# A change to a kernel

A Trainium2 kernel in Tile for eight cores. Each change is traced through the code before it is run; then its result is given, and at the end why.

## The inputs

From the reference program:

~~~python
D_MODEL = 2048
BATCH = 1
SEQ = 256
DEPTH = 1
GRID_W = 64
NA_HEAD_DIM = 64
NA_WIDTH = D_MODEL // 2
NA_HEADS = NA_WIDTH // NA_HEAD_DIM
NA_WIN_ROWS = 8
NA_WIN_COLS = 16
HG_KEY_DIM = 128
HG_VAL_DIM = 128
HG_WIDTH = D_MODEL // 2
HG_HEADS = HG_WIDTH // HG_VAL_DIM
HG_KEY_WIDTH = HG_HEADS * HG_KEY_DIM
HG_CHUNK = 64
N_BRANCHES = 2
NORM_EPS = 1e-6
IN_COLS = 4 * NA_WIDTH + 3 * HG_KEY_WIDTH + 2 * HG_WIDTH + N_BRANCHES * D_MODEL
kernel_name = "hybrid_natten_hgrn2_gated_merge_encoder"
_drawn_inputs = setup_float32
def setup_float32(seed: int = 0) -> dict:
    key = jax.random.key(0)
    ks = jax.random.split(key, 11)
    f32 = jnp.float32
    nrm = lambda k, s: jax.random.normal(k, s, f32)
    x = nrm(ks[0], (BATCH, SEQ, D_MODEL))
    norm_pre_w = 1.0 + 0.02 * nrm(ks[1], (DEPTH, D_MODEL))
    w_in = nrm(ks[2], (DEPTH, D_MODEL, IN_COLS)) * D_MODEL ** -0.5
    b_gate = 0.02 * nrm(ks[3], (DEPTH, N_BRANCHES * D_MODEL))
    na_rel_bias = 0.1 * nrm(ks[4], (DEPTH, NA_HEADS, 2 * NA_WIN_ROWS - 1, 2 * NA_WIN_COLS - 1))
    hg_lb_logits = 0.5 * nrm(ks[5], (DEPTH + 1, 2, HG_KEY_WIDTH))
    hg_norm_w = 1.0 + 0.02 * nrm(ks[6], (DEPTH, HG_WIDTH))
    w_branch = nrm(ks[7], (DEPTH, NA_WIDTH + HG_WIDTH, D_MODEL)) * NA_WIDTH ** -0.5
    w_out = nrm(ks[8], (DEPTH, D_MODEL, D_MODEL)) * D_MODEL ** -0.5
    norm_post_w = 1.0 + 0.02 * nrm(ks[9], (DEPTH, D_MODEL))
    return {"x": x, "norm_pre_w": norm_pre_w, "w_in": w_in, "b_gate": b_gate,
            "na_rel_bias": na_rel_bias, "hg_lb_logits": hg_lb_logits, "hg_norm_w": hg_norm_w,
            "w_branch": w_branch, "w_out": w_out, "norm_post_w": norm_post_w}
def setup_float32(seed=0):
    import zlib
    import numpy as np
    out = dict(_drawn_inputs(seed))
    spreads = {}
    factors = {'b_gate': 8.0, 'na_rel_bias': 12.269, 'hg_norm_w': 11.446, 'norm_post_w': 11.275}
    for name, (base, spread) in spreads.items():
        noise = np.random.default_rng([zlib.crc32(name.encode()), seed]).standard_normal(out[name].shape)
        drawn = base * np.exp(spread * noise) if base else spread * noise
        out[name] = __import__('jax').numpy.asarray(drawn.astype(out[name].dtype))
    for name, factor in factors.items():
        out[name] = (out[name] * factor).astype(out[name].dtype)
    return out
def setup_inputs():
    return {k: jnp.asarray(v).astype(jnp.bfloat16) for k, v in setup_float32(0).items()}
~~~

## The kernel

This version passes the check below.

~~~python
from contextlib import ExitStack
import concourse.bass as bass
import concourse.tile as tile
from concourse import mybir
BF = mybir.dt.bfloat16
F32 = mybir.dt.float32
I8 = mybir.dt.int8
ACT = mybir.ActivationFunctionType
ALU = mybir.AluOpType
AX = mybir.AxisListType
GROUP = [list(range(8))]
ALL8 = ("core_a", "core_b", "hbm")
T = 256
D = 2048
KC = 16
EPS = 1e-6
CLAMP = -40.0
def input_shard_spec():
    return {
        "na_rel_bias": (None, ALL8, None, None),
        "hg_lb_logits": (None, None, ALL8),
        "hg_norm_w": (None, ALL8),
        "w_branch": (None, None, ALL8),
        "w_out": (None, None, ALL8),
        "norm_post_w": (None, ALL8),
    }
def kernel(tc, ins, outs):
    nc = tc.nc
    V, S, G, PE, SP = nc.vector, nc.scalar, nc.gpsimd, nc.tensor, nc.sync
    x, w_in = ins["x"], ins["w_in"]
    out = outs[0]
    PSUM = bass.MemoryType.PSUM
    with tc.tile_pool(name="sb", bufs=1) as sb, tc.tile_pool(name="wk", bufs=2) as wk, tc.tile_pool(
        name="ps", bufs=4, space=PSUM
    ) as ps, ExitStack() as sched:
        ptx = ExitStack()
        ptp = ptx.enter_context(tc.tile_pool(name="pt", bufs=1, space=PSUM))
        def bank(dt=F32):
            return ps.tile([128, 512 if dt == F32 else 1024], dt, name="bank", tag="bank")
        def gbank():
            return pgp.tile([128, 512], F32, name="gbank", tag="gbank")
        def lbank():
            return plp.tile([128, 512], F32, name="lbank", tag="lbank")
        sched.enter_context(tc.manual_schedule())
        epst = sb.tile([128, 1], F32, name="epst")
        G.memset(epst[:], EPS)
        one1 = sb.tile([128, 1], F32, name="one1")
        G.memset(one1[:], 1.0)
        def rsqrt(dst, src, scale):
            S.activation(out=dst, in_=src, func=ACT.Ln, scale=scale, bias=epst[:, 0:1])
            S.activation(out=dst, in_=dst, func=ACT.Exp, scale=-0.5)
        zz = sb.tile([128, 512], BF, name="zz")
        V.memset(zz[:], 0.0)
        S.preload_act_table_set("natural_log_exp_and_others")
        xs = [sb.tile([128, D], BF, name=f"xs{tt}") for tt in range(2)]
        for tt in range(2):
            SP.dma_start(out=xs[tt][:], in_=x[0, tt * 128 : (tt + 1) * 128, :])
        pid = SP.partition_id()
        vpid = V.partition_id()
        vec = sb.tile([KC + 5, 128], BF, name="vec")
        S.dma_start(out=vec[0:KC, :], in_=ins["norm_pre_w"][0, :].rearrange("(k p) -> k p", p=128))
        S.dma_start(out=vec[KC : KC + 4, :], in_=ins["hg_lb_logits"][:, :, :].rearrange("l d p -> (l d) p"))
        S.dma_start(out=vec[KC + 4 : KC + 5, :], in_=ins["hg_norm_w"][:, :])
        def split(name, n):
            return [sb.tile([128, KC // 2, n], BF, name=f"{name}{h}") for h in range(2)]
        def of(t):
            return lambda k: t[k // 8][:, k % 8, :]
        def load_cols(t, base, parts=(0, 1)):
            n = t[0].shape[2]
            for h in parts:
                SP.dma_start(
                    out=t[h][:],
                    in_=w_in[0, h * 1024 : (h + 1) * 1024, bass.ds(pid * n + base, n)].rearrange("(k p) c -> p k c", p=128),
                )
        def load_full(t, src, order=(0, 1)):
            for h in order:
                SP.dma_start(out=t[h][:], in_=src[0, h * 1024 : (h + 1) * 1024, :].rearrange("(k p) c -> p k c", p=128))
        def hold(*tiles):
            for t in tiles:
                G.memset(t[:, 0, 0:1], 0.0)
        def load_sec(w, base):
            for j in range(4):
                SP.dma_start(
                    out=w[j][:],
                    in_=w_in[0, bass.ds((pid % 2) * 1024, 1024), bass.ds((pid // 2) * 1024 + (base + j * 256), 256)].rearrange("(k p) c -> p k c", p=128),
                )
        (t_hz,) = (split(n, 128) for n in ("w_hz",))
        w_hg = [sb.tile([128, 8, 256], BF, name=f"w_hg{j}") for j in range(4)]
        w_na = [sb.tile([128, 8, 256], BF, name=f"w_na{j}") for j in range(4)]
        t_ga, t_gb = w_hg[0:2], w_hg[2:4]
        t_wb, t_wo = (split(n, 256) for n in ("wb", "wo"))
        w_hz, w_ga, w_gb, wb, wo = (of(t) for t in (t_hz, t_ga, t_gb, t_wb, t_wo))
        load_sec(w_hg, 4096)
        load_sec(w_na, 0)
        ident = sb.tile([128, 128], BF, name="ident")
        G.memset(ident[:], 1.0)
        G.affine_select(out=ident[:], in_=ident[:], pattern=[[-1, 128]], compare_op=ALU.is_equal, fill=0.0, base=0, channel_multiplier=1)
        scs = sb.tile([128, 8], F32, name="scs")
        G.memset(scs[:], 1.0)
        G.memset(scs[:, 0:2], 0.125)
        scl = sb.tile([128, 1], F32, name="scl")
        V.tensor_copy(scl[:], scs[:, bass.ds(vpid, 1)])
        oEa = [sb.tile([128, 8, 128], BF, name=f"oEa{tt}") for tt in range(2)]
        oEb = sb.tile([128, 8, T], BF, name="oEb")
        yE = [[sb.tile([128, 8, 128], BF, name=f"yE{tt}{c}") for c in range(2)] for tt in range(2)]
        zE = [[sb.tile([128, 8, 128], BF, name=f"zE{tt}{n}") for n in range(2)] for tt in range(2)]
        sE = [sb.tile([128, 8, 2], BF, name=f"sE{tt}") for tt in range(2)]
        ra = sb.tile([128, 8, T], BF, name="ra")
        rah = sb.tile([128, 8, T], BF, name="rah")
        bufs = oEa + [oEb] + yE[0] + yE[1] + zE[0] + zE[1] + sE + [ra, rah]
        cc = sched.enter_context(tc.collective(replica_groups=GROUP, shared_outs=[t[:] for t in bufs], sems=len(bufs)))
        used = []
        def gather(dst, src, **pat):
            sem = cc.sems[len(used)]
            used.append(sem)
            inc = cc.remote_dma_broadcast_einops(dst, src, remote_sem=sem, **(pat or {"repeat": "R p f -> S p R f"}))
            cc.wait_inc(sem, inc, acquire=[dst])
        ones = sb.tile([128, 128], BF, name="ones")
        G.memset(ones[:], 1.0)
        onef = sb.tile([128, 128], F32, name="onef")
        G.memset(onef[:], 1.0)
        z16 = sb.tile([128, 2, 2, T], BF, name="z16")
        G.memset(z16[:], 0.0)
        lf1 = sb.tile([128, 2, 32], F32, name="lf1")
        lf2 = sb.tile([128, 2, 32], F32, name="lf2")
        G.memset(lf1[:], 0.0)
        G.memset(lf2[:], 0.0)
        qz = sb.tile([128, 2, T], BF, name="qz")
        G.memset(qz[:], 0.0)
        mf = sb.tile([128, 2, 2, 16], I8, name="mf")
        mb = sb.tile([128, 2, 2, 16], I8, name="mb")
        for m_, sgn in ((mf, 1), (mb, -1)):
            G.memset(m_[:], 1)
            for b in range(4):
                blk = m_[32 * b : 32 * b + 32, :, :, :]
                G.affine_select(out=blk, in_=blk, pattern=[[0, 2], [16 * sgn, 2], [sgn, 16]], compare_op=ALU.is_ge, fill=0.0, base=0, channel_multiplier=-sgn)
                if sgn == 1:
                    G.affine_select(out=blk, in_=blk, pattern=[[0, 2], [-16, 2], [0, 16]], compare_op=ALU.is_ge, fill=0.0, base=0, channel_multiplier=1)
                else:
                    G.affine_select(out=blk, in_=blk, pattern=[[0, 2], [16, 2], [0, 16]], compare_op=ALU.is_ge, fill=0.0, base=15, channel_multiplier=-1)
        flip = sb.tile([128, 128], BF, name="flip")
        G.memset(flip[:], 0.0)
        for p0 in (0, 64):
            G.memset(flip[p0 : p0 + 64, p0 : p0 + 64], 1.0)
            G.affine_select(out=flip[p0 : p0 + 64, p0 : p0 + 64], in_=flip[p0 : p0 + 64, p0 : p0 + 64], pattern=[[1, 64]], compare_op=ALU.is_equal, fill=0.0, base=-63, channel_multiplier=1)
        mk = sb.tile([128, 6, 64], BF, name="mk")
        G.memset(mk[:], 0.0)
        for p0 in (0, 64):
            lo, hi = mk[p0 : p0 + 64, :, 0:48], mk[p0 : p0 + 64, :, 16:64]
            G.affine_select(out=lo, in_=lo, pattern=[[0, 6], [1, 48]], compare_op=ALU.is_ge, fill=-1e30, base=-55, channel_multiplier=1)
            G.affine_select(out=hi, in_=hi, pattern=[[0, 6], [-1, 48]], compare_op=ALU.is_ge, fill=-1e30, base=54, channel_multiplier=-1)
        xT = sb.tile([128, KC, T], BF, name="xT")
        ss = sb.tile([128, 2, 4], F32, name="ss")
        rs = sb.tile([128, 2], F32, name="rs")
        vecf = sb.tile([128, KC + 5], F32, name="vecf")
        npwf = vecf
        pwm = bank()
        for _ in range(6):
            PE.matmul(pwm[:], lhsT=zz[:, 0:128], rhs=zz[:], start=True, stop=True)
        V.memset(ss[:], 0.0)
        junk = [sb.tile([128, D], BF, name=f"junk{tt}") for tt in range(2)]
        def sumsq(tt, j, c0, c1, c2):
            S.activation(out=junk[tt][:, c0:c1], in_=xs[tt][:, c0:c1], func=ACT.Square, accum_out=ss[:, tt, j : j + 1])
            V.scalar_tensor_tensor(out=junk[tt][:, c1:c2], in0=xs[tt][:, c1:c2], scalar=1.0, in1=xs[tt][:, c1:c2], op0=ALU.mult, op1=ALU.mult, accum_out=ss[:, tt, j + 1 : j + 2])
        pnw = bank(BF)
        sumsq(0, 0, 0, 1024, D)
        sumsq(1, 0, 0, 640, 1152)
        pts = [ptp.tile([128, 4, T], BF, name=f"pt{b}") for b in range(4)]
        def xpose(tt, b):
            for kk in range(4):
                k = b * 4 + kk
                PE.transpose(pts[b][:, kk, tt * 128 : tt * 128 + 128], xs[tt][:, k * 128 : (k + 1) * 128], ident[:])
        def xevac_v(b):
            V.tensor_tensor(out=xT[:, b * 4 : b * 4 + 4, :], in0=pts[b][:], in1=vecf[:, b * 4 : b * 4 + 4].unsqueeze(2).to_broadcast([128, 4, T]), op=ALU.mult)
        def xevac_s(b):
            for kk in range(4):
                k = b * 4 + kk
                S.activation(out=xT[:, k, :], in_=pts[b][:, kk, :], func=ACT.Copy, scale=vecf[:, k : k + 1])
        xTh = sb.tile([128, 8, T], BF, name="xTh")
        def xhalf(b):
            V.tensor_copy(xTh[:, b * 4 : b * 4 + 4, :], xT[:, bass.ds((vpid % 2) * 8 + b * 4, 4), :])
        for b in (0, 2, 1, 3):
            xpose(0, b)
        PE.transpose(pnw[:, 0 : KC + 5], vec[:], ident[0 : KC + 5, 0 : KC + 5])
        V.tensor_copy(vecf[:], pnw[:, 0 : KC + 5])
        for b in (0, 2, 1, 3):
            xpose(1, b)
        dl = sb.tile([128, 2, 2], F32, name="dl")
        xevac_v(0)
        xevac_s(2)
        xhalf(0)
        xevac_v(1)
        xevac_s(3)
        xhalf(1)
        sumsq(1, 2, 1152, 1600, D)
        V.tensor_reduce(out=rs[:], in_=ss[:], axis=AX.X, op=ALU.add)
        rsqrt(rs[:], rs[:], 1.0 / D)
        dg = sb.tile([128, 2, 128], F32, name="dg")
        V.tensor_tensor(out=dl[:, 0, :], in0=vecf[:, KC + 2 : KC + 4], in1=vecf[:, KC : KC + 2], op=ALU.subtract)
        V.tensor_tensor(out=dl[:, 1, :], in0=vecf[:, KC : KC + 2], in1=vecf[:, KC + 2 : KC + 4], op=ALU.subtract)
        S.activation(out=dg[:, 0, :], in_=ident[:], func=ACT.Copy, scale=rs[:, 0:1])
        V.tensor_scalar(out=dg[:, 1, :], in0=ident[:], scalar1=rs[:, 1:2], scalar2=None, op0=ALU.mult)
        S.activation(out=dl[:], in_=dl[:], func=ACT.Exp)
        lb2 = sb.tile([128, 2, 2], F32, name="lb2")
        V.tensor_scalar(out=lb2[:], in0=dl[:], scalar1=1.0, scalar2=None, op0=ALU.add)
        V.reciprocal(out=lb2[:], in_=lb2[:])
        lnol = sb.tile([128, 2], F32, name="lnol")
        S.activation(out=lnol[:], in_=lb2[:, 1, :], func=ACT.Ln)
        rrow = sb.tile([128, T], F32, name="rrow")
        def times_rrow(dst, src, n):
            V.tensor_tensor(out=dst, in0=src, in1=bass.AP(tensor=rrow[:].tensor, offset=rrow[:].offset, ap=[list(rrow[:].ap[0]), [0, n], [1, T]]), op=ALU.mult)
        def rrow_mm():
            pr = bank()
            for tt in range(2):
                PE.matmul(pr[:, tt * 128 : tt * 128 + 128], lhsT=onef[:], rhs=dg[:, tt, :], start=True, stop=True)
            S.copy(rrow[:], pr[:, 0:T])
        def projT(dst, w, k0=0, k1=KC):
            for k in range(k0, k1):
                PE.matmul(dst, lhsT=w(k), rhs=xT[:, k, :], start=(k == 0), stop=(k == KC - 1))
        def sec_mm(w, j, rhs, p, ks):
            for k, dd in [(k, dd) for k in ks for dd in range(2)] if ks else [(k, dd) for dd in range(2) for k in range(8)]:
                first, last = (k == ks[0], k == ks[-1]) if ks else (k == 0, k == 7)
                PE.matmul(p[dd], lhsT=w[j][:, k, dd * 128 : dd * 128 + 128], rhs=rhs[:, k, :], start=first, stop=last)
        def two(split=False):
            p = bank()
            return [p[:, 0:T], bank()[:, 0:T] if split else p[:, T : 2 * T]]
        ph = sb.tile([128, 8, T], BF, name="ph")
        xTn = sb.tile([128, 8, T], BF, name="xTn")
        ptx.close()
        plp = sched.enter_context(tc.tile_pool(name="pl", bufs=2, space=PSUM))
        pgp = sched.enter_context(tc.tile_pool(name="pg", bufs=2, space=PSUM))
        for j in range(4):
            p = two(j == 0)
            sec_mm(w_hg, j, xTh, p, list(range(8)) if j == 0 else None)
            if j == 0:
                rrow_mm()
            for dd in range(2):
                times_rrow(ph[:, 2 * j + dd : 2 * j + dd + 1, :], p[dd].unsqueeze(1), 1)
            if j in (0, 1):
                times_rrow(xTn[:, 4 * j : 4 * j + 4, :], xTh[:, 4 * j : 4 * j + 4, :], 4)
        gather(rah[:], ph[:], rearrange="R p s f -> s p R f")
        hold(t_ga[0])
        load_cols(t_ga, 9216)
        NBW = 5 * 31 + 64
        nbx = sb.tile([128, 2, NBW], BF, name="nbx")
        nb = sb.tile([128, 2, 6, 64], BF, name="nb")
        for r in range(2):
            SP.dma_start(
                out=nbx[r * 64 : r * 64 + 64, :, :],
                in_=bass.AP(tensor=ins["na_rel_bias"], offset=(5 - r) * 31 - 48, ap=[[1, 64], [465, 2], [1, NBW]]),
            )
        bg = sb.tile([4, 128], BF, name="bg")
        for b in range(2):
            SP.dma_start(out=bg[2 * b : 2 * b + 2, :], in_=ins["b_gate"][0, bass.ds(pid * 256 + 2048 * b, 256)].rearrange("(c p) -> c p", p=128))
        load_cols(t_gb, 9216 + 2048, (0,))
        qk = sb.tile([128, 3, T], F32, name="qk")
        ZW = 264
        Z = sb.tile([128, 2, ZW], F32, name="Z")
        V.memset(Z[:, :, 0:1], 0.0)
        zt = Z[:]
        fst = [None, None]
        rahs = rah[:].rearrange("p (s m) t -> p s m t", m=2)
        def forget_a(d):
            fl = wk.tile([128, T], F32, name="fl")
            fst[d] = fl
            V.tensor_tensor(out=fl[:], in0=rahs[:, 1 + d, 0, :], in1=rahs[:, 1 + d, 1, :], op=ALU.add)
            V.tensor_scalar(out=fl[:], in0=fl[:], scalar1=CLAMP, scalar2=None, op0=ALU.max)
        def forget_b(d):
            fl = fst[d]
            e = wk.tile([128, T], F32, name="e")
            S.activation(out=e[:], in_=fl[:], func=ACT.Exp, scale=-1.0)
            l1 = wk.tile([128, T], F32, name="l1")
            S.activation(out=l1[:], in_=e[:], func=ACT.Ln, bias=one1[:, 0:1])
            l2 = wk.tile([128, T], F32, name="l2")
            S.activation(out=l2[:], in_=e[:], func=ACT.Ln, scale=lb2[:, 0, d : d + 1], bias=one1[:, 0:1])
            V.tensor_tensor_scan(out=Z[:, d, 1 : 1 + T], data0=l2[:], data1=l1[:], initial=0.0, op0=ALU.add, op1=ALU.subtract)
            G.tensor_tensor(out=fl[:], in0=fl[:], in1=l1[:], op=ALU.add)
            S.activation(out=qk[:, 2 * d, :], in_=fl[:], func=ACT.Exp, scale=-1.0, bias=lnol[:, d : d + 1])
        def zap(off, dims):
            return bass.AP(tensor=zt.tensor, offset=zt.offset + off, ap=[list(zt.ap[0])] + dims)
        def rel(dst, blk, ref):
            n = T // blk
            V.tensor_tensor(
                out=dst.rearrange("p d (n b) -> p d n b", b=blk),
                in0=zap(1, [[ZW - 1, 2], [blk, n], [1, blk]]),
                in1=zap(ref, [[ZW, 2], [blk, n], [0, blk]]),
                op=ALU.subtract)
        lvl, dvs = {}, {}
        def level_a(B):
            dv = sb.tile([128, 2, T], F32, name=f"dv{B}")
            dvs[B] = dv
            rel(dv[:], 2 * B, B)
            dvv = dv[:].rearrange("p d (n h b) -> p (d n) h b", h=2, b=B)
            S.activation(out=dvv[:, :, 0, :], in_=dvv[:, :, 0, :], func=ACT.Exp, scale=-1.0)
            S.activation(out=dvv[:, :, 1, :], in_=dvv[:, :, 1, :], func=ACT.Exp, scale=1.0)
        def level_b(B):
            dv5 = dvs[B][:].rearrange("p d (n h b) -> p d n h b", h=2, b=B)
            q5 = qk[:].rearrange("p d (n h b) -> p d n h b", h=2, b=B)
            if B > 16:
                L = sb.tile([128, 2, T], BF, name=f"L{B}")
                L5 = L[:].rearrange("p d (n h b) -> p d n h b", h=2, b=B)
                V.tensor_tensor(out=L5[:, :, :, 0, :], in0=dv5[:, :, :, 0, :], in1=q5[:, 0:2, :, 0, :], op=ALU.mult)
                G.tensor_tensor(out=L5[:, :, :, 1, :], in0=dv5[:, :, :, 1, :], in1=q5[:, 1:3, :, 1, :], op=ALU.mult)
                lvl[B] = L
            else:
                zv = z16[:].rearrange("p d w (n h b) -> p d w n h b", h=2, b=16)
                for d in range(2):
                    V.tensor_tensor(out=zv[:, d, d, :, 0, :], in0=dv5[:, d, :, 0, :], in1=q5[:, d, :, 0, :], op=ALU.mult)
                    G.tensor_tensor(out=zv[:, d, 1 - d, :, 1, :], in0=dv5[:, d, :, 1, :], in1=q5[:, d + 1, :, 1, :], op=ALU.mult)
        def level_mm(B):
            L = lvl[B]
            for n in range(T // (2 * B)):
                lo, mid, hi = n * 2 * B, n * 2 * B + B, (n + 1) * 2 * B
                for d in range(2):
                    s0, s1 = (lo, mid) if d == 0 else (mid, hi)
                    t0, t1 = (mid, hi) if d == 0 else (lo, mid)
                    PE.matmul(ppv[s0 % 128 : s0 % 128 + B, s0 // 128, t0:t1], lhsT=L[:, d, s0:s1], rhs=L[:, d, t0:t1], start=True, stop=True)
        pa = sb.tile([128, 8, T], BF, name="pa")
        def na_mm(j, engines):
            p = two(j == 3)
            sec_mm(w_na, j, xTn, p, None)
            for dd, e in enumerate(engines):
                if e == "s":
                    S.activation(out=pa[:, 2 * j + dd, :], in_=p[dd], func=ACT.Copy, scale=scl[:, 0:1])
                else:
                    V.tensor_scalar(out=pa[:, 2 * j + dd, :], in0=p[dd], scalar1=scl[:, 0:1], scalar2=None, op0=ALU.mult)
        def turn(dst, r4):
            for kt in range(2):
                for m in range(2):
                    PE.matmul(dst[:, kt * 128 : kt * 128 + 128], lhsT=r4[:, m, kt * 128 : kt * 128 + 128], rhs=ident[:], start=(m == 0), stop=(m == 1))
        gt = sb.tile([128, 2, 2, T], F32, name="gt")
        def gate_mm(pg, c, wg, h):
            for k in range(4 * h, 4 * h + 4):
                PE.matmul(pg[:, 0:T], lhsT=wg(k)[:, c * 128 : c * 128 + 128], rhs=xT[:, k, :], start=(k == 0), stop=(k == KC - 1))
        def gate_pre(b, c, pg):
            V.tensor_tensor(out=gt[:, b, c, :], in0=pg[:, 0:T], in1=rrow[:], op=ALU.mult)
        def gate_tanh(b, c):
            S.activation(out=gt[:, b, c, :], in_=gt[:, b, c, :], func=ACT.Tanh, scale=0.5, bias=bgf[:, 2 * b + c : 2 * b + c + 1])
        na_mm(0, "ss")
        for d in range(2):
            forget_a(d)
        na_mm(1, "vv")
        for d in range(2):
            forget_b(d)
        V.tensor_tensor(out=qk[:, 1, :], in0=rahs[:, 0, 0, :], in1=rahs[:, 0, 1, :], op=ALU.add)
        na_mm(2, "vs")
        level_a(128)
        level_a(64)
        na_mm(3, "sv")
        gather(ra[:], pa[:], rearrange="R p s f -> s p R f")
        hold(t_hz[0])
        load_cols(t_hz, 8192)
        load_cols(t_gb, 9216 + 2048, (1,))
        load_full(t_wb, ins["w_branch"])
        wpost = sb.tile([128, 256], BF, name="wpost")
        SP.dma_start(out=wpost[:], in_=bass.AP(tensor=ins["norm_post_w"], offset=0, ap=[[0, 128], [1, 256]]))
        hv = sb.tile([128, 2, 128], BF, name="hv")
        pv = lbank()
        pp = lbank()
        ppv = pp[:].rearrange("p (a t) -> p a t", t=T)
        turn(pv, rahs[:, 3, :, :])
        level_b(128)
        level_a(32)
        level_b(64)
        level_a(16)
        S.copy(hv[:].rearrange("p k d -> p (k d)"), pv[:, 0:T])
        dm = sb.tile([128, 2, T], F32, name="dm")
        rel(dm[:], 16, 8)
        V.tensor_scalar(out=dm[:], in0=dm[:], scalar1=-80.0, scalar2=80.0, op0=ALU.max, op1=ALU.min)
        ep = sb.tile([128, 2, T], F32, name="ep")
        en = sb.tile([128, 2, T], F32, name="en")
        S.activation(out=ep[:], in_=dm[:], func=ACT.Exp)
        S.activation(out=en[:], in_=dm[:], func=ACT.Exp, scale=-1.0)
        pga = [gbank(), gbank()]
        for c in range(2):
            for h in range(4):
                gate_mm(pga[c], c, w_ga, h)
        for B in (128, 64):
            level_mm(B)
        za = sb.tile([128, T], F32, name="za")
        zb = sb.tile([128, T], F32, name="zb")
        sga = sb.tile([128, T], F32, name="sga")
        sgb = sb.tile([128, T], F32, name="sgb")
        oTb = sb.tile([128, T], BF, name="oTb")
        ras = ra[:].rearrange("p (s m) t -> p s m t", m=2)
        kT = sb.tile([128, T], BF, name="kT")
        def qadd(h):
            hs = slice(h * 64, h * 64 + 64)
            V.tensor_tensor(out=qz[hs, h, :], in0=ras[hs, 0, 0, :], in1=ras[hs, 0, 1, :], op=ALU.add)
        def sigmoid_clamped(dst, z):
            S.activation(out=dst, in_=z, func=ACT.Exp, scale=-1.0)
            S.activation(out=dst, in_=dst, func=ACT.Ln, bias=one1[:, 0:1])
            S.activation(out=dst, in_=dst, func=ACT.Exp, scale=-1.0)
        qadd(0)
        V.tensor_tensor(out=kT[:], in0=ras[:, 1, 0, :], in1=ras[:, 1, 1, :], op=ALU.add)
        qadd(1)
        for h in range(2):
            G.tensor_tensor(
                out=nb[:, h, :, :], in0=bass.AP(tensor=nbx[:].tensor, offset=nbx[:].offset + h * NBW, ap=[list(nbx[:].ap[0]), [31, 6], [1, 64]]),
                in1=mk[:], op=ALU.add)
        level_b(32)
        level_b(16)
        lq = sb.tile([128, 2, T], BF, name="lq")
        lk = sb.tile([128, 2, T], BF, name="lk")
        V.tensor_tensor(out=lq[:, 0, :], in0=ep[:, 0, :], in1=qk[:, 1, :], op=ALU.mult)
        G.tensor_tensor(out=lk[:, 1, :], in0=ep[:, 1, :], in1=qk[:, 2, :], op=ALU.mult)
        V.tensor_tensor(out=lk[:, 0, :], in0=en[:, 0, :], in1=qk[:, 0, :], op=ALU.mult)
        V.tensor_tensor(out=lq[:, 1, :], in0=en[:, 1, :], in1=qk[:, 1, :], op=ALU.mult)
        G.tensor_tensor(out=za[:], in0=ras[:, 3, 0, :], in1=ras[:, 3, 1, :], op=ALU.add)
        G.tensor_scalar(out=za[:], in0=za[:], scalar1=CLAMP, scalar2=None, op0=ALU.max)
        sps, mxs, pes, sms = [], [], [], []
        for qt in range(2):
            sp = bank()
            spv = sp[:].rearrange("p (h t) -> p h t", t=T)
            sps.append(spv)
            for h in range(2):
                PE.matmul(spv[:, h, :], lhsT=qz[:, h, qt * 128 : qt * 128 + 128], rhs=kT[:], start=True, stop=False)
                PE.matmul(spv[:, h, :], lhsT=flip[:], rhs=nb[:, h, 2 - 2 * qt : 6 - 2 * qt, :].rearrange("p j c -> p (j c)"), start=False, stop=True)
            mx = wk.tile([128, 2], F32, name="mx")
            V.tensor_reduce(out=mx[:], in_=spv, axis=AX.X, op=ALU.max, negate=True)
            mxs.append(mx)
            pe = wk.tile([128, 2, T], BF, name="pe")
            sm = wk.tile([128, 2], F32, name="sm")
            pes.append(pe)
            sms.append(sm)
            for h in range(2):
                S.activation(out=pe[:, h, :], in_=spv[:, h, :], func=ACT.Exp, bias=mx[:, h : h + 1], accum_out=sm[:, h : h + 1])
        pw = bank()
        turn(pw, ras[:, 2, :, :])
        av = sb.tile([128, 2, 128], BF, name="av")
        V.tensor_copy(av[:], pw[:, 0:T].rearrange("p (k d) -> p k d", k=2))
        for c in range(2):
            gate_pre(0, c, pga[c])
        sigmoid_clamped(sga[:], za[:])
        pz = bank()
        projT(pz[:, 0:T], w_hz, 0, KC)
        pl = lbank()
        plv = pl[:, 0:128].rearrange("p (v a t) -> p v a t", v=2, a=2)
        level_mm(32)
        for a in range(2):
            for b in range(4):
                c0 = a * 128 + b * 32
                o = slice(b * 32, b * 32 + 32)
                for d in range(2):
                    PE.matmul(ppv[o, a, c0 : c0 + 32], lhsT=z16[:, d, 0, c0 : c0 + 32], rhs=z16[:, d, 1, c0 : c0 + 32], start=(d == 0), stop=(d == 1))
        for a in range(2):
            for b in range(4):
                c0 = a * 128 + b * 32
                o = slice(b * 32, b * 32 + 32)
                for d in range(2):
                    PE.matmul(plv[o, d, a, :], lhsT=lk[:, d, c0 : c0 + 32], rhs=lq[:, d, c0 : c0 + 32], start=True, stop=True)
        PTs = []
        for qt in range(2):
            V.reciprocal(out=sms[qt][:], in_=sms[qt][:])
            dq = wk.tile([128, 2, 128], BF, name="dq")
            for h in range(2):
                V.tensor_scalar(out=dq[:, h, :], in0=ident[:], scalar1=sms[qt][:, h : h + 1], scalar2=None, op0=ALU.mult)
            ptb = bank()
            pq_ = ptb[:].rearrange("p (h a t) -> p h a t", h=2, t=128)
            for h in range(2):
                for kt in range(2):
                    PE.matmul(pq_[:, h, kt, :], lhsT=pes[qt][:, h, kt * 128 : kt * 128 + 128], rhs=dq[:, h, :], start=True, stop=True)
            PTs.append((wk.tile([128, 2, 2, 128], BF, name="PT"), pq_))
        pT = sb.tile([128, 2, T], BF, name="pT")
        S.copy(pT[:, 0, :], ppv[:, 0, :])
        S.copy(pT[:, 1, :], ppv[:, 1, :])
        S.copy(PTs[0][0][:], PTs[0][1])
        S.copy(PTs[1][0][:], PTs[1][1])
        V.tensor_tensor(out=zb[:], in0=pz[:, 0:T], in1=rrow[:], op=ALU.mult)
        V.tensor_scalar(out=zb[:], in0=zb[:], scalar1=CLAMP, scalar2=None, op0=ALU.max)
        V.copy_predicated(lf1[:].rearrange("p a t -> p (a t)"), mf[:].rearrange("p a h t -> p (a h t)"), plv[:, 0, :, :].rearrange("p a t -> p (a t)"))
        V.copy_predicated(lf2[:].rearrange("p a t -> p (a t)"), mb[:].rearrange("p a h t -> p (a h t)"), plv[:, 1, :, :].rearrange("p a t -> p (a t)"))
        V.tensor_tensor(out=lf1[:], in0=lf1[:], in1=lf2[:], op=ALU.add)
        def diag(ap, b):
            return bass.AP(tensor=ap.tensor, offset=ap.offset + b * 32, ap=[list(ap.ap[0]), [T + 128, 2], [1, 32]])
        for b in range(4):
            o = slice(b * 32, b * 32 + 32)
            V.tensor_tensor(out=diag(pT[o, :, :], b), in0=diag(ppv[o, :, :], b), in1=lf1[o, :, :], op=ALU.add)
        G.tensor_tensor(out=za[:], in0=za[:], in1=sga[:], op=ALU.mult)
        pgb = [gbank(), gbank()]
        for h in (0, 1):
            gate_mm(pgb[0], 0, w_gb, h)
        oTa = [sb.tile([128, 128], BF, name=f"oTa{tt}") for tt in range(2)]
        for tt in range(2):
            ts = slice(tt * 128, tt * 128 + 128)
            poa = bank()
            for h in range(2):
                for kt in range(2):
                    PE.matmul(poa[:, h * 128 : (h + 1) * 128], lhsT=av[:, kt, :], rhs=PTs[tt][0][:, h, kt, :], start=(kt == 0), stop=(kt == 1))
            for h in range(2):
                hs = slice(h * 64, h * 64 + 64)
                V.tensor_tensor(out=oTa[tt][hs, :], in0=poa[hs, h * 128 : (h + 1) * 128], in1=za[hs, ts], op=ALU.mult)
            gather(oEa[tt][:], oTa[tt][:])
        hold(t_wo[0])
        load_full(t_wo, ins["w_out"], (0,))
        G.tensor_scalar(out=wpost[:], in0=wpost[:], scalar1=0.5, scalar2=None, op0=ALU.mult)
        po = bank()
        for st in range(2):
            PE.matmul(po[:, 0:T], lhsT=hv[:, st, :], rhs=pT[:, st, :], start=(st == 0), stop=(st == 1))
        osq = sb.tile([128, T], BF, name="osq")
        S.activation(out=osq[:], in_=po[:, 0:T], func=ACT.Square)
        ob = sb.tile([128, T], F32, name="ob")
        V.tensor_copy(ob[:], po[:, 0:T])
        sigmoid_clamped(sgb[:], zb[:])
        for h in (2, 3):
            gate_mm(pgb[0], 0, w_gb, h)
        pn = bank()
        PE.matmul(pn[:, 0:T], lhsT=ones[:], rhs=osq[:], start=True, stop=True)
        rb = sb.tile([128, T], F32, name="rb")
        rsqrt(rb[:], pn[:, 0:T], 1.0 / 128)
        bgf = sb.tile([128, 4], F32, name="bgf")
        pbg = bank(BF)
        PE.transpose(pbg[:, 0:4], bg[:], ident[0:4, 0:4])
        V.tensor_scalar(out=bgf[:], in0=pbg[:, 0:4], scalar1=0.5, scalar2=None, op0=ALU.mult)
        S.preload_act_table_set("exp_and_others")
        V.scalar_tensor_tensor(out=ob[:], in0=ob[:], scalar=vecf[:, KC + 4 : KC + 5], in1=zb[:], op0=ALU.mult, op1=ALU.mult)
        V.tensor_tensor(out=ob[:], in0=ob[:], in1=sgb[:], op=ALU.mult)
        V.tensor_tensor(out=oTb[:], in0=ob[:], in1=rb[:], op=ALU.mult)
        gather(oEb[:], oTb[:])
        hold(t_wo[1])
        load_full(t_wo, ins["w_out"], (1,))
        for h in range(4):
            gate_mm(pgb[1], 1, w_gb, h)
        for c in range(2):
            gate_tanh(0, c)
        for c in range(2):
            gate_pre(1, c, pgb[c])
            gate_tanh(1, c)
        S.preload_act_table_set("natural_log_exp_and_others")
        yT = [[sb.tile([128, 128], BF, name=f"yT{tt}{c}") for c in range(2)] for tt in range(2)]
        py = {}
        def y_mm(tt, c, b):
            if (tt, c) not in py:
                py[tt, c] = bank()[:, 0:256].rearrange("p (b t) -> p b t", b=2)
            ts = slice(tt * 128, tt * 128 + 128)
            for r in range(8):
                PE.matmul(py[tt, c][:, b, :], lhsT=wb(b * 8 + r)[:, c * 128 : c * 128 + 128], rhs=oEb[:, r, ts] if b else oEa[tt][:, r, :], start=(r == 0), stop=(r == 7))
        def y_out(tt, c):
            ts = slice(tt * 128, tt * 128 + 128)
            yg = wk.tile([128, 2, 128], F32, name="yg")
            V.scalar_tensor_tensor(out=yg[:], in0=gt[:, :, c, ts], scalar=1.0, in1=py[tt, c], op0=ALU.add, op1=ALU.mult)
            V.tensor_tensor(out=yT[tt][c][:], in0=yg[:, 0, :], in1=yg[:, 1, :], op=ALU.add)
            gather(yE[tt][c][:], yT[tt][c][:])
        y_mm(0, 0, 0)
        y_mm(0, 1, 0)
        y_mm(1, 0, 0)
        for c in range(2):
            y_mm(0, c, 1)
            y_out(0, c)
        y_mm(1, 1, 0)
        for c in range(2):
            y_mm(1, c, 1)
            y_out(1, c)
        px = [[gbank(), gbank()], [lbank(), lbank()]]
        for tt in range(2):
            for i in range(2):
                PE.matmul(px[tt][i][:], lhsT=ident[:], rhs=xs[tt][:, 1024 + i * 512 : 1536 + i * 512], start=True, stop=False)
        def rstd(tt):
            sst = wk.tile([128, 1], F32, name="sst")
            V.tensor_reduce(out=sst[:], in_=sE[tt][:, :, :], axis=AX.XY, op=ALU.add)
            rsqrt(sst[:], sst[:], 0.25 / D)
            return sst
        sst = [None, None]
        for tt in range(2):
            szb = wk.tile([128, 2], BF, name="szb")
            zm = [wk.tile([128, 128], BF, name=f"zm{n}") for n in range(2)]
            for n in range(2):
                pzz = bank()
                for c in range(2):
                    for r in range(8):
                        PE.matmul(pzz[:, 0:128], lhsT=yE[tt][c][:, r, :], rhs=wo(2 * r + c)[:, n * 128 : n * 128 + 128], start=(c == 0 and r == 0), stop=(c == 1 and r == 7))
                junk2 = wk.tile([128, 128], BF, name="junk2")
                if n == 0:
                    V.tensor_tensor(out=zm[n][:], in0=pzz[:, 0:128], in1=wpost[:, n * 128 : n * 128 + 128], op=ALU.mult)
                    gather(zE[tt][0][:], zm[0][:])
                with nc.allow_low_precision(reason="each of the 16 partial sums is rounded once"):
                    S.activation(out=junk2[:], in_=pzz[:, 0:128], func=ACT.Square, accum_out=szb[:, n : n + 1])
                if n == 1:
                    gather(sE[tt][:], szb[:])
                    V.tensor_tensor(out=zm[n][:], in0=pzz[:, 0:128], in1=wpost[:, n * 128 : n * 128 + 128], op=ALU.mult)
                    gather(zE[tt][1][:], zm[1][:])
        sst[0] = rstd(0)
        def put(tt, v, c0):
            SP.dma_start(out=out[0, tt * 128 : (tt + 1) * 128, c0 : c0 + 512], in_=v)
        for tt in range(2):
            f = sb.tile([128, 8, 256], BF, name=f"f{tt}")
            dz = wk.tile([128, 128], BF, name="dz")
            S.activation(out=dz[:], in_=ident[:], func=ACT.Copy, scale=sst[tt][:, 0:1])
            for n in range(2):
                cs = slice(n * 128, n * 128 + 128)
                V.tensor_scalar(out=f[:, 0:4, cs], in0=zE[tt][n][:, 0:4, :], scalar1=sst[tt][:, 0:1], scalar2=None, op0=ALU.mult)
            for i in range(2):
                r = 4 + 2 * i
                pxv = px[tt][i][:].rearrange("p (r n c) -> p r n c", r=2, n=2)
                for n in range(2):
                    PE.matmul(pxv[:, :, n, :], lhsT=dz[:], rhs=zE[tt][n][:, r : r + 2, :], start=False, stop=(n == 1))
            def fv(i):
                return f[:, 2 * i : 2 * i + 2, :].rearrange("p r c -> p (r c)")
            def addx(E, i):
                E.tensor_tensor(out=fv(i), in0=fv(i), in1=xs[tt][:, i * 512 : i * 512 + 512], op=ALU.add)
            if tt == 0:
                addx(V, 0)
                put(tt, fv(0), 0)
                addx(G, 1)
                sst[1] = rstd(1)
                V.tensor_copy(fv(2), px[tt][0][:])
                put(tt, fv(2), 1024)
                put(tt, fv(1), 512)
                late = (fv(3), px[tt][1])
            else:
                S.copy(late[0], late[1][:])
                put(0, late[0], 1536)
                for i in range(2):
                    addx(V, i)
                    put(tt, fv(i), 512 * i)
                    if i == 0:
                        S.copy(fv(2), px[tt][0][:])
                        put(tt, fv(2), 1024)
                S.copy(f[:, 6, :], px[tt][1][:, 0:256])
                V.tensor_copy(f[:, 7, :], px[tt][1][:, 256:512])
                put(tt, fv(3), 1536)
~~~

## The check

Each version is built for the chip and then run in the instruction-level simulator with its race detector on. The run must end, and the outputs must be finite and agree with the reference within bounds. A version can fail by a data race, a semaphore race, a deadlock, NaN or inf, wrong values, a read of memory that it has not written, or a refusal by the build. The simulator fills memory that was never written with NaN and refuses most reads of bytes that still belong to an earlier tile. Tile gives a tile its slot at its first write; tiles of one tag take their slots in the order in which the code first writes them, while other ready work may be reordered; a deadlock over slots is found when the kernel is built.

## Change 1, to the kernel above

~~~diff
--- before.py
+++ after.py
@@ -30,13 +30,17 @@
     x, w_in = ins["x"], ins["w_in"]
     out = outs[0]
     PSUM = bass.MemoryType.PSUM
+    PSUM = bass.MemoryType.PSUM
     with tc.tile_pool(name="sb", bufs=1) as sb, tc.tile_pool(name="wk", bufs=2) as wk, tc.tile_pool(
-        name="ps", bufs=4, space=PSUM
-    ) as ps, ExitStack() as sched:
+        name="ps", bufs=2, space=PSUM
+    ) as ps, tc.tile_pool(name="pg", bufs=2, space=PSUM) as pgp, ExitStack() as sched:
         ptx = ExitStack()
         ptp = ptx.enter_context(tc.tile_pool(name="pt", bufs=1, space=PSUM))
+        pools, turns = [ps], [0]
         def bank(dt=F32):
-            return ps.tile([128, 512 if dt == F32 else 1024], dt, name="bank", tag="bank")
+            p = pools[turns[0] // 2 % len(pools)]
+            turns[0] += 1
+            return p.tile([128, 512 if dt == F32 else 1024], dt, name="bank", tag="bank")
         def gbank():
             return pgp.tile([128, 512], F32, name="gbank", tag="gbank")
         def lbank():
@@ -87,9 +91,10 @@
         (t_hz,) = (split(n, 128) for n in ("w_hz",))
         w_hg = [sb.tile([128, 8, 256], BF, name=f"w_hg{j}") for j in range(4)]
         w_na = [sb.tile([128, 8, 256], BF, name=f"w_na{j}") for j in range(4)]
-        t_ga, t_gb = w_hg[0:2], w_hg[2:4]
-        t_wb, t_wo = (split(n, 256) for n in ("wb", "wo"))
+        t_gb = w_hg[0:2]
+        t_ga, t_wb, t_wo = (split(n, 256) for n in ("w_ga", "wb", "wo"))
         w_hz, w_ga, w_gb, wb, wo = (of(t) for t in (t_hz, t_ga, t_gb, t_wb, t_wo))
+        load_cols(t_ga, 9216, (0,))
         load_sec(w_hg, 4096)
         load_sec(w_na, 0)
         ident = sb.tile([128, 128], BF, name="ident")
@@ -158,10 +163,12 @@
         for _ in range(6):
             PE.matmul(pwm[:], lhsT=zz[:, 0:128], rhs=zz[:], start=True, stop=True)
         V.memset(ss[:], 0.0)
-        junk = [sb.tile([128, D], BF, name=f"junk{tt}") for tt in range(2)]
+        junk = [sb.tile([128, 1024], BF, name=f"junk{e}") for e in range(2)]
         def sumsq(tt, j, c0, c1, c2):
-            S.activation(out=junk[tt][:, c0:c1], in_=xs[tt][:, c0:c1], func=ACT.Square, accum_out=ss[:, tt, j : j + 1])
-            V.scalar_tensor_tensor(out=junk[tt][:, c1:c2], in0=xs[tt][:, c1:c2], scalar=1.0, in1=xs[tt][:, c1:c2], op0=ALU.mult, op1=ALU.mult, accum_out=ss[:, tt, j + 1 : j + 2])
+            if c1 > c0:
+                S.activation(out=junk[0][:, 0 : c1 - c0], in_=xs[tt][:, c0:c1], func=ACT.Square, accum_out=ss[:, tt, j : j + 1])
+            if c2 > c1:
+                V.scalar_tensor_tensor(out=junk[1][:, 0 : c2 - c1], in0=xs[tt][:, c1:c2], scalar=1.0, in1=xs[tt][:, c1:c2], op0=ALU.mult, op1=ALU.mult, accum_out=ss[:, tt, j + 1 : j + 2])
         pnw = bank(BF)
         sumsq(0, 0, 0, 1024, D)
         sumsq(1, 0, 0, 640, 1152)
@@ -192,7 +199,7 @@
         xevac_v(1)
         xevac_s(3)
         xhalf(1)
-        sumsq(1, 2, 1152, 1600, D)
+        sumsq(1, 2, 1152, D, D)
         V.tensor_reduce(out=rs[:], in_=ss[:], axis=AX.X, op=ALU.add)
         rsqrt(rs[:], rs[:], 1.0 / D)
         dg = sb.tile([128, 2, 128], F32, name="dg")
@@ -207,8 +214,8 @@
         lnol = sb.tile([128, 2], F32, name="lnol")
         S.activation(out=lnol[:], in_=lb2[:, 1, :], func=ACT.Ln)
         rrow = sb.tile([128, T], F32, name="rrow")
-        def times_rrow(dst, src, n):
-            V.tensor_tensor(out=dst, in0=src, in1=bass.AP(tensor=rrow[:].tensor, offset=rrow[:].offset, ap=[list(rrow[:].ap[0]), [0, n], [1, T]]), op=ALU.mult)
+        def times_rrow(dst, src, n, E=V):
+            E.tensor_tensor(out=dst, in0=src, in1=bass.AP(tensor=rrow[:].tensor, offset=rrow[:].offset, ap=[list(rrow[:].ap[0]), [0, n], [1, T]]), op=ALU.mult)
         def rrow_mm():
             pr = bank()
             for tt in range(2):
@@ -217,30 +224,44 @@
         def projT(dst, w, k0=0, k1=KC):
             for k in range(k0, k1):
                 PE.matmul(dst, lhsT=w(k), rhs=xT[:, k, :], start=(k == 0), stop=(k == KC - 1))
-        def sec_mm(w, j, rhs, p, ks):
+        def sec_mm(w, j, rhs, p, ks=None):
             for k, dd in [(k, dd) for k in ks for dd in range(2)] if ks else [(k, dd) for dd in range(2) for k in range(8)]:
-                first, last = (k == ks[0], k == ks[-1]) if ks else (k == 0, k == 7)
-                PE.matmul(p[dd], lhsT=w[j][:, k, dd * 128 : dd * 128 + 128], rhs=rhs[:, k, :], start=first, stop=last)
+                PE.matmul(p[dd], lhsT=w[j][:, k, dd * 128 : dd * 128 + 128], rhs=rhs[:, k, :], start=(k == 0), stop=(k == 7))
         def two(split=False):
             p = bank()
             return [p[:, 0:T], bank()[:, 0:T] if split else p[:, T : 2 * T]]
         ph = sb.tile([128, 8, T], BF, name="ph")
         xTn = sb.tile([128, 8, T], BF, name="xTn")
+        gt = sb.tile([128, 2, 2, T], F32, name="gt")
+        def gate_mm(pg, c, wg, h):
+            for k in range(4 * h, 4 * h + 4):
+                PE.matmul(pg[:, 0:T], lhsT=wg(k)[:, c * 128 : c * 128 + 128], rhs=xT[:, k, :], start=(k == 0), stop=(k == KC - 1))
+        def gate_pre(b, c, pg):
+            V.tensor_tensor(out=gt[:, b, c, :], in0=pg[:, 0:T], in1=rrow[:], op=ALU.mult)
+        def gate_tanh(b, c):
+            S.activation(out=gt[:, b, c, :], in_=gt[:, b, c, :], func=ACT.Tanh, scale=0.5, bias=bgf[:, 2 * b + c : 2 * b + c + 1])
+        pga = [gbank(), gbank()]
+        p0 = two(True)
+        for q in range(2):
+            for c in range(2):
+                gate_mm(pga[c], c, w_ga, q)
+            sec_mm(w_hg, 0, xTh, p0, range(4 * q, 4 * q + 4))
         ptx.close()
+        pools.append(sched.enter_context(tc.tile_pool(name="pm", bufs=2, space=PSUM)))
         plp = sched.enter_context(tc.tile_pool(name="pl", bufs=2, space=PSUM))
-        pgp = sched.enter_context(tc.tile_pool(name="pg", bufs=2, space=PSUM))
+        rrow_mm()
         for j in range(4):
-            p = two(j == 0)
-            sec_mm(w_hg, j, xTh, p, list(range(8)) if j == 0 else None)
-            if j == 0:
-                rrow_mm()
+            p = two() if j else p0
+            if j:
+                sec_mm(w_hg, j, xTh, p)
             for dd in range(2):
                 times_rrow(ph[:, 2 * j + dd : 2 * j + dd + 1, :], p[dd].unsqueeze(1), 1)
-            if j in (0, 1):
-                times_rrow(xTn[:, 4 * j : 4 * j + 4, :], xTh[:, 4 * j : 4 * j + 4, :], 4)
+            if j == 0:
+                times_rrow(xTn[:, 0:4, :], xTh[:, 0:4, :], 4)
+                times_rrow(xTn[:, 4:8, :], xTh[:, 4:8, :], 4, G)
         gather(rah[:], ph[:], rearrange="R p s f -> s p R f")
-        hold(t_ga[0])
-        load_cols(t_ga, 9216)
+        hold(t_ga[1])
+        load_cols(t_ga, 9216, (1,))
         NBW = 5 * 31 + 64
         nbx = sb.tile([128, 2, NBW], BF, name="nbx")
         nb = sb.tile([128, 2, 6, 64], BF, name="nb")
@@ -252,6 +273,7 @@
         bg = sb.tile([4, 128], BF, name="bg")
         for b in range(2):
             SP.dma_start(out=bg[2 * b : 2 * b + 2, :], in_=ins["b_gate"][0, bass.ds(pid * 256 + 2048 * b, 256)].rearrange("(c p) -> c p", p=128))
+        load_cols(t_hz, 8192)
         load_cols(t_gb, 9216 + 2048, (0,))
         qk = sb.tile([128, 3, T], F32, name="qk")
         ZW = 264
@@ -265,17 +287,18 @@
             fst[d] = fl
             V.tensor_tensor(out=fl[:], in0=rahs[:, 1 + d, 0, :], in1=rahs[:, 1 + d, 1, :], op=ALU.add)
             V.tensor_scalar(out=fl[:], in0=fl[:], scalar1=CLAMP, scalar2=None, op0=ALU.max)
-        def forget_b(d):
-            fl = fst[d]
-            e = wk.tile([128, T], F32, name="e")
-            S.activation(out=e[:], in_=fl[:], func=ACT.Exp, scale=-1.0)
-            l1 = wk.tile([128, T], F32, name="l1")
-            S.activation(out=l1[:], in_=e[:], func=ACT.Ln, bias=one1[:, 0:1])
-            l2 = wk.tile([128, T], F32, name="l2")
-            S.activation(out=l2[:], in_=e[:], func=ACT.Ln, scale=lb2[:, 0, d : d + 1], bias=one1[:, 0:1])
-            V.tensor_tensor_scan(out=Z[:, d, 1 : 1 + T], data0=l2[:], data1=l1[:], initial=0.0, op0=ALU.add, op1=ALU.subtract)
-            G.tensor_tensor(out=fl[:], in0=fl[:], in1=l1[:], op=ALU.add)
-            S.activation(out=qk[:, 2 * d, :], in_=fl[:], func=ACT.Exp, scale=-1.0, bias=lnol[:, d : d + 1])
+        def forget_b():
+            es = [[wk.tile([128, T], F32, name=f"e{i}") for i in range(3)] for d in range(2)]
+            for d in range(2):
+                S.activation(out=es[d][0][:], in_=fst[d][:], func=ACT.Exp, scale=-1.0)
+            for d in range(2):
+                e, l1, l2 = es[d]
+                S.activation(out=l1[:], in_=e[:], func=ACT.Ln, bias=one1[:, 0:1])
+                S.activation(out=l2[:], in_=e[:], func=ACT.Ln, scale=lb2[:, 0, d : d + 1], bias=one1[:, 0:1])
+                V.tensor_tensor_scan(out=Z[:, d, 1 : 1 + T], data0=l2[:], data1=l1[:], initial=0.0, op0=ALU.add, op1=ALU.subtract)
+                G.tensor_tensor(out=fst[d][:], in0=fst[d][:], in1=l1[:], op=ALU.add)
+            for d in range(2):
+                S.activation(out=qk[:, 2 * d, :], in_=fst[d][:], func=ACT.Exp, scale=-1.0, bias=lnol[:, d : d + 1])
         def zap(off, dims):
             return bass.AP(tensor=zt.tensor, offset=zt.offset + off, ap=[list(zt.ap[0])] + dims)
         def rel(dst, blk, ref):
@@ -287,10 +310,14 @@
                 op=ALU.subtract)
         lvl, dvs = {}, {}
         def level_a(B):
+            level_rel(B)
+            level_exp(B)
+        def level_rel(B):
             dv = sb.tile([128, 2, T], F32, name=f"dv{B}")
             dvs[B] = dv
             rel(dv[:], 2 * B, B)
-            dvv = dv[:].rearrange("p d (n h b) -> p (d n) h b", h=2, b=B)
+        def level_exp(B):
+            dvv = dvs[B][:].rearrange("p d (n h b) -> p (d n) h b", h=2, b=B)
             S.activation(out=dvv[:, :, 0, :], in_=dvv[:, :, 0, :], func=ACT.Exp, scale=-1.0)
             S.activation(out=dvv[:, :, 1, :], in_=dvv[:, :, 1, :], func=ACT.Exp, scale=1.0)
         def level_b(B):
@@ -318,7 +345,7 @@
         pa = sb.tile([128, 8, T], BF, name="pa")
         def na_mm(j, engines):
             p = two(j == 3)
-            sec_mm(w_na, j, xTn, p, None)
+            sec_mm(w_na, j, xTn, p)
             for dd, e in enumerate(engines):
                 if e == "s":
                     S.activation(out=pa[:, 2 * j + dd, :], in_=p[dd], func=ACT.Copy, scale=scl[:, 0:1])
@@ -328,28 +355,20 @@
             for kt in range(2):
                 for m in range(2):
                     PE.matmul(dst[:, kt * 128 : kt * 128 + 128], lhsT=r4[:, m, kt * 128 : kt * 128 + 128], rhs=ident[:], start=(m == 0), stop=(m == 1))
-        gt = sb.tile([128, 2, 2, T], F32, name="gt")
-        def gate_mm(pg, c, wg, h):
-            for k in range(4 * h, 4 * h + 4):
-                PE.matmul(pg[:, 0:T], lhsT=wg(k)[:, c * 128 : c * 128 + 128], rhs=xT[:, k, :], start=(k == 0), stop=(k == KC - 1))
-        def gate_pre(b, c, pg):
-            V.tensor_tensor(out=gt[:, b, c, :], in0=pg[:, 0:T], in1=rrow[:], op=ALU.mult)
-        def gate_tanh(b, c):
-            S.activation(out=gt[:, b, c, :], in_=gt[:, b, c, :], func=ACT.Tanh, scale=0.5, bias=bgf[:, 2 * b + c : 2 * b + c + 1])
         na_mm(0, "ss")
         for d in range(2):
             forget_a(d)
+        V.tensor_tensor(out=qk[:, 1, :], in0=rahs[:, 0, 0, :], in1=rahs[:, 0, 1, :], op=ALU.add)
         na_mm(1, "vv")
-        for d in range(2):
-            forget_b(d)
-        V.tensor_tensor(out=qk[:, 1, :], in0=rahs[:, 0, 0, :], in1=rahs[:, 0, 1, :], op=ALU.add)
+        forget_b()
         na_mm(2, "vs")
-        level_a(128)
-        level_a(64)
+        level_rel(128)
+        level_rel(64)
         na_mm(3, "sv")
+        level_exp(128)
+        level_exp(64)
         gather(ra[:], pa[:], rearrange="R p s f -> s p R f")
-        hold(t_hz[0])
-        load_cols(t_hz, 8192)
+        hold(t_gb[1])
         load_cols(t_gb, 9216 + 2048, (1,))
         load_full(t_wb, ins["w_branch"])
         wpost = sb.tile([128, 256], BF, name="wpost")
@@ -358,7 +377,6 @@
         pv = lbank()
         pp = lbank()
         ppv = pp[:].rearrange("p (a t) -> p a t", t=T)
-        turn(pv, rahs[:, 3, :, :])
         level_b(128)
         level_a(32)
         level_b(64)
@@ -371,10 +389,12 @@
         en = sb.tile([128, 2, T], F32, name="en")
         S.activation(out=ep[:], in_=dm[:], func=ACT.Exp)
         S.activation(out=en[:], in_=dm[:], func=ACT.Exp, scale=-1.0)
-        pga = [gbank(), gbank()]
         for c in range(2):
-            for h in range(4):
+            for h in (2, 3):
                 gate_mm(pga[c], c, w_ga, h)
+        turn(pv, rahs[:, 3, :, :])
+        pz = bank()
+        projT(pz[:, 0:T], w_hz, 0, KC)
         for B in (128, 64):
             level_mm(B)
         za = sb.tile([128, T], F32, name="za")
@@ -394,6 +414,8 @@
         qadd(0)
         V.tensor_tensor(out=kT[:], in0=ras[:, 1, 0, :], in1=ras[:, 1, 1, :], op=ALU.add)
         qadd(1)
+        for c in range(2):
+            gate_pre(0, c, pga[c])
         for h in range(2):
             G.tensor_tensor(
                 out=nb[:, h, :, :], in0=bass.AP(tensor=nbx[:].tensor, offset=nbx[:].offset + h * NBW, ap=[list(nbx[:].ap[0]), [31, 6], [1, 64]]),
@@ -429,11 +451,10 @@
         turn(pw, ras[:, 2, :, :])
         av = sb.tile([128, 2, 128], BF, name="av")
         V.tensor_copy(av[:], pw[:, 0:T].rearrange("p (k d) -> p k d", k=2))
-        for c in range(2):
-            gate_pre(0, c, pga[c])
         sigmoid_clamped(sga[:], za[:])
-        pz = bank()
-        projT(pz[:, 0:T], w_hz, 0, KC)
+        pgb = [gbank(), gbank()]
+        for h in (0, 1):
+            gate_mm(pgb[0], 0, w_gb, h)
         pl = lbank()
         plv = pl[:, 0:128].rearrange("p (v a t) -> p v a t", v=2, a=2)
         level_mm(32)
@@ -477,9 +498,6 @@
             o = slice(b * 32, b * 32 + 32)
             V.tensor_tensor(out=diag(pT[o, :, :], b), in0=diag(ppv[o, :, :], b), in1=lf1[o, :, :], op=ALU.add)
         G.tensor_tensor(out=za[:], in0=za[:], in1=sga[:], op=ALU.mult)
-        pgb = [gbank(), gbank()]
-        for h in (0, 1):
-            gate_mm(pgb[0], 0, w_gb, h)
         oTa = [sb.tile([128, 128], BF, name=f"oTa{tt}") for tt in range(2)]
         for tt in range(2):
             ts = slice(tt * 128, tt * 128 + 128)
~~~

### Trace

1. Hunks in order.
 - Pools: `ps` goes from 4 to 2 bufs; `pg` (2) opens early; `bank()` picks a pool by `turns[0] // 2 % len(pools)`.
 - Weights: `t_gb` becomes `w_hg[0:2]`; `t_ga` becomes its own split pair `w_ga0/1`, and half 0 is loaded early.
 - `junk` becomes two [128, 1024] tiles; `sumsq` skips empty ranges; the last call is (1, 2, 1152, D, D).
 - `times_rrow` takes an engine; `sec_mm` uses k == 0 and k == 7 for start and stop.
 - `gt` and the gate helpers move up; `pga`, `p0` and the first gate half run before `ptx.close()`; pool `pm` is opened and appended; `rrow_mm()` moves before the j loop.
 - `hold` and loads are regrouped for `t_ga[1]`, `t_hz` and `t_gb[1]`.
 - `forget_b` uses tags e0, e1, e2 for both d; `level_a` is split in two.
 - `turn(pv...)`, `pz`, `gate_pre(0, c)` and `pgb` move.

2. PSUM total. Each `pt` tile is [128, 4, 256] bf16, 2048 bytes, one bank, and there are four. Before the close: ps 2 + pg 2 + pt 4 = 8. After it: ps 2 + pg 2 + pm 2 + pl 2 = 8. The Trainium skill's PSUM page gives 8 banks per partition, so both phases fit exactly. `pt` is the last pool opened when `ptx.close()` runs, so pool nesting is in order.

3. Which pool does each `bank()` call take? The counter is read before it is incremented.
 - `pwm = bank()`: turn 0, one pool, ps.
 - `pnw = bank(BF)`: turn 1, ps.
 - `p0 = two(True)`: `p = bank()` is turn 2; with `split` true the second `bank()` is turn 3. `pools` still holds only `ps`, so both are in ps.
 - `pga = [gbank(), gbank()]` does not touch the counter.
 - `pools.append(...)` makes the length 2.
 - `rrow_mm()`: `pr = bank()` is turn 4; 4 // 2 = 2, 2 % 2 = 0, so it is ps again, not pm.
 - j = 1: turn 5, 5 // 2 = 2, ps. j = 2 and 3: turns 6 and 7, pm.

4. Occupancy of ps, tag "bank", two slots. `pwm` takes one and `pnw` the other. `pwm` has only its six warm-up matmuls, so it is released after them. `pnw` is last read by `V.tensor_copy(vecf[:], pnw[:, 0 : KC + 5])`, before p0 is written. So `p0[0]` and `p0[1]` obtain the two slots when their first matmuls run. No wait on anything later occurs up to this point.

5. Can `pr` get a slot in ps? Its first write is `PE.matmul(pr[:, tt * 128 ...], lhsT=onef[:], rhs=dg[:, tt, :], ...)`, and it needs `p0[0]` or `p0[1]` released. The readers of p0 are in the j = 0 trip: `times_rrow(ph[:, 2 * j + dd ...], p[dd].unsqueeze(1), 1)` with `p = two() if j else p0`. Those are the only reads, both come after `rrow_mm()` in the code, and a tile is released only after all its accessors.

6. Could these reads run ahead of `pr`? `times_rrow` takes `in1` from `rrow`, and the only writer of `rrow` is `S.copy(rrow[:], pr[:, 0:T])` inside `rrow_mm`. So p0's release needs the multiply, the multiply needs `rrow`, `rrow` needs `pr`, and `pr` needs a slot that p0 holds. The chain closes on itself. Reordering other ready work breaks no link, since every one is a data or slot dependency.

7. Does the earlier form have the same chain? There j = 0 used `two(True)` and then `pr` from a pool of 4. With `pwm` and `pnw` in the other two slots and long finished, `pr` had a free slot. The shrink to two slots per pool, with the counter's parity, removes that slack. Had turn 4 mapped to pm, `pr` would have had an empty slot; the arithmetic in step 3 gives index 0.

8. Accumulation of p0 interleaved with the gates: q = 0 runs k 0 to 3 with start at k = 0, and q = 1 runs k 4 to 7 with stop at 7. `pga[0]`, `pga[1]`, `p0[0]` and `p0[1]` are four separate banks, so the PSUM page's rule that a second starting group clears the first group's bits is not met.

9. `w_ga` data before the first gate half: `gate_mm(pga[c], c, w_ga, q)` for q 0 and 1 reads k 0 to 7, all of `t_ga[0]`, which `load_cols(t_ga, 9216, (0,))` fills earlier. Half 1 is loaded with `(1,)` after `hold(t_ga[1])`, before h in (2, 3) reads it. `t_gb` now reuses `w_hg0/1`; its loads overwrite tiles that the section matmuls have read, and Tile tracks that order.

10. `ss` column (1, 3) is no longer written, because c2 == c1 = D. `V.memset(ss[:], 0.0)` covers it. The 896 columns from 1152 to 2048 fit the 1024-wide junk tile, as do the 1024 of the first call.

11. GpSimd multiply: `times_rrow(xTn[:, 4:8, :], xTh[:, 4:8, :], 4, G)` has SBUF operands only (`xTn`, `xTh`, `rrow`). The Trainium skill bars GpSimd from PSUM, and no operand here is in PSUM.

12. `forget_b`: three tags with two bufs each, first written as d = 0 and d = 1. Six tiles fill six slots and none waits. `fst[d]` has two `fl` slots. This closes.

13. SBUF growth: `w_ga` adds 2 × 8 × 256 × 2 = 8192 bytes; `junk` saves 4096; `wk` keeps three two-buf F32 tags. Growth is small.

14. Weighing: steps 8 to 13 close. Steps 3 to 6 form a cycle over two slots that holds on every schedule, and it lies early in the kernel. Slot assignment is resolved when the kernel is built, so the expected first failure is a deadlock reported there, with `pr` waiting for a slot of p0.

Verdict before the run: it deadlocks (chance of passing: 3 in 100).

### Result

The version deadlocked.

~~~text
concourse.bass_interp.DeadlockException: Deadlock detected!
Tile bank_366 (needed by I-367, InstMatmult from kernel.py::222) is waiting for a slot of tag 'bank' (without tag= or offset=, a tile's tag is its name) of pool 'ps' (bufs=2); all of that tag's slots are held by bank_325, bank_326.
If the tiles on a line above must be live at the same time, raise bufs= for their tag or give some of them another tag.
Core 0, ins I-368, InstMatmult from kernel.py::222 deadlocked waiting for instruction I-367, InstMatmult from kernel.py::222 to start in instruction I-368
Core 0, ins I-369, InstTensorCopy from kernel.py::223 deadlocked waiting for instruction I-368, InstMatmult from kernel.py::222 to complete in instruction I-369
Core 0, ins I-369, InstTensorCopy from kernel.py::223 deadlocked waiting for instruction I-367, InstMatmult from kernel.py::222 to complete in instruction I-369
Core 0, ins I-370, InstTensorTensor from kernel.py::218 deadlocked waiting for instruction I-369, InstTensorCopy from kernel.py::223 to complete in instruction I-370
Core 0, ins I-371, InstTensorTensor from kernel.py::218 deadlocked waiting for instruction I-369, InstTensorCopy from kernel.py::223 to complete in instruction I-371
Core 0, ins I-371, InstTensorTensor from kernel.py::218 deadlocked waiting for instruction I-370, InstTensorTensor from kernel.py::218 to start in instruction I-371
Core 0, ins I-372, InstTensorTensor from kernel.py::218 deadlocked waiting for instruction I-371, InstTensorTensor from kernel.py::218 to start in instruction I-372
Core 0, ins I-375, InstMatmult from kernel.py::229 deadlocked waiting for instr
~~~

## Trying a fix

Steps 3 to 6 found it: `bank_366` is `pr`, `bank_325` and `bank_326` are `p0`, I-369 is the copy to `rrow`. Turn 4 must pick `pm`, so it goes first in `pools`. The code also reads `pv` into `hv` above the moved `turn`; that copy moves below it.

~~~diff
--- before.py
+++ after.py
@@ -248,5 +248,5 @@
             sec_mm(w_hg, 0, xTh, p0, range(4 * q, 4 * q + 4))
         ptx.close()
-        pools.append(sched.enter_context(tc.tile_pool(name="pm", bufs=2, space=PSUM)))
+        pools.insert(0, sched.enter_context(tc.tile_pool(name="pm", bufs=2, space=PSUM)))
         plp = sched.enter_context(tc.tile_pool(name="pl", bufs=2, space=PSUM))
         rrow_mm()
@@ -382,5 +382,4 @@
         level_b(64)
         level_a(16)
-        S.copy(hv[:].rearrange("p k d -> p (k d)"), pv[:, 0:T])
         dm = sb.tile([128, 2, T], F32, name="dm")
         rel(dm[:], 16, 8)
@@ -394,4 +393,5 @@
                 gate_mm(pga[c], c, w_ga, h)
         turn(pv, rahs[:, 3, :, :])
+        S.copy(hv[:].rearrange("p k d -> p (k d)"), pv[:, 0:T])
         pz = bank()
         projT(pz[:, 0:T], w_hz, 0, KC)
~~~

Turns 4 and 5 take `pm`, turns 6 and 7 `ps` after `p0` is read. Later, `pz` at turn 13 holds one `pm` slot while `pw` and the first `ptb` use the other in turn. `pl` waits for `pv`, which `hv` now reads after its write. PSUM stays at 8 banks. The main risk left is another hidden fault among the many moves or in SBUF space. Chance of passing: 86 in 100.

The patched version passed the check.

The run confirms that with `pm` first in `pools` the build finds an order and the outputs agree; the patched version was not run on a chip. The patch cures the fault for the check and keeps both pools and the early gate half. "Turn 4 must pick `pm`" is too strong: `pl` also has free slots there, so `lbank()` was another place to mend. Neither the pool change nor the moved copy was tested alone.

## Why change 1 failed

By the check, a tile needs a free slot at its first write, and Tile frees a slot only after the tile's last access. The first version had `bufs=4`, so `pr` had a slot beside `p0`.

The second fault has its own rule: a tile has to be written before it is read. In the first version `turn(pv, rahs[:, 3, :, :])` stood above `S.copy(hv[:]..., pv[:, 0:T])`, which protected that read.

On a chip. The build stops while the instructions are being ordered, so no program exists and nothing reaches a chip.

The trace in hindsight. Steps 3 to 6 decided it, and the message confirms the tag, the pool, bufs=2 and two holders. Step 13 has its byte counts right, but its "`wk` keeps three two-buf F32 tags" is a miscount that leaves out `fl`; with `e0`, `e1`, `e2` there are four such F32 [128, T] tags, against `fl`, `e`, `l1`, `l2` before, so the count is unchanged. The trace missed a second fault: change 1 moved `turn(pv, rahs[:, 3, :, :])` below the copy that reads `pv`, a read of unwritten PSUM (never reached by a run, since the build stops first); the patched version moves the copy after it. Step 1 listed the moved `turn(pv...)` but no later step checked it. The result bears out step 6: reordering did not break the chain.

To carry over. When a change splits one pool among several and picks the pool by a counter, number each call by hand and check that a tile needed to release others does not land in the pool they fill. When a write block moves down, look for its reader left above it.
